# A change to a kernel

A Trainium2 kernel in Tile. Each change is traced through the code before it is run; then its result is given, and at the end why.

## The inputs

From the reference program:

~~~python
D_MODEL = 1024
BATCH = 1
SEQ = 256
DEPTH = 1
CHUNK = 64
GMLP_BLOCK = 128
GMLP_GROUPS = 4
GMLP_WIDTH = D_MODEL
GMLP_GROUP_DIM = GMLP_WIDTH // GMLP_GROUPS
SB_HEADS = 16
SB_HEAD_DIM = 64
SB_WIDTH = SB_HEADS * SB_HEAD_DIM
SB_QBLOCK = 128
D_FF = 2816
N_BRANCHES = 2
D_IN = 2 * GMLP_WIDTH + 3 * SB_WIDTH + N_BRANCHES * D_MODEL
EPS = 1e-6
DEPTH_2 = 2
N_HEADS = 16
HEAD_DIM = D_MODEL // N_HEADS
D_FF_2 = 4 * D_MODEL
N_A_LAYERS = DEPTH_2 // 2
N_B_LAYERS = DEPTH_2 - N_A_LAYERS
MOBA_BLOCK = 256
MOBA_TOPK = 3
MOBA_Q_CHUNK = 16
FOX_Q_BLOCK = 128
RMS_EPS = 1e-6
NEG_INF = -1e30
_drawn_inputs = setup_inputs
def setup_inputs(seed=0):
    out = dict(first_inputs(seed))
    for name, value in second_inputs(seed + 1).items():
        if name != "x":
            out[name + "_2"] = value
    return out
def setup_inputs(seed=0):
    import zlib
    import numpy as np
    out = dict(_drawn_inputs(seed))
    spreads = {}
    factors = {'b_gate': 5.164,
     'gmlp_ln_g': 4.17,
     'gmlp_ln_b': 3.738,
     'ff2_norm': 2.975,
     'attn_norm_2': 8.0,
     'kv_norm_2': 8.0,
     'mlp_norm_2': 3.553,
     'final_norm_2': 2.854}
    for name, (base, spread) in spreads.items():
        noise = np.random.default_rng([zlib.crc32(name.encode()), seed]).standard_normal(out[name].shape)
        drawn = base * np.exp(spread * noise) if base else spread * noise
        out[name] = __import__('jax').numpy.asarray(drawn.astype(out[name].dtype))
    for name, factor in factors.items():
        out[name] = (out[name] * factor).astype(out[name].dtype)
    return out
~~~

## The kernel

This version passes the check below.

~~~python
from contextlib import ExitStack
import concourse.bass as bass
import concourse.tile as tile
from concourse import mybir
from concourse._compat import with_exitstack
F32 = mybir.dt.float32
F32R = mybir.dt.float32r
BF = mybir.dt.bfloat16
I32 = mybir.dt.int32
AF = mybir.ActivationFunctionType
OP = mybir.AluOpType
AX = mybir.AxisListType
D = 1024
T = 256
DFF = 2816
DFF2 = 4096
EPS = 1e-6
NEG = -1e30
RAW = 6
HI = 5
LO = 4
class Group:
    def __init__(self, ring, srcs, ktiles, xin, tok=False, stagger=False):
        self.ring, self.srcs, self.ktiles, self.xin = ring, srcs, ktiles, xin
        self.tok, self.stagger = tok, stagger
        self.width = sum(c for _, _, c in srcs)
        self.banks = self.width // 256
        self.kph = 1024 // self.width
        self.ps = None
@with_exitstack
def decoder_kernel(
    ctx: ExitStack,
    tc: tile.TileContext,
    x, ff1_norm, ff1_w_gate, ff1_w_up, ff1_w_down, mix_norm, w_in, b_gate, gmlp_ln_g, gmlp_ln_b,
    gmlp_w_s, gmlp_b_s, w_branch_a, w_branch_b, w_out, ff2_norm, ff2_w_gate, ff2_w_up,
    ff2_w_down, final_norm, attn_norm_2, moba_w_qkv_2, fox_w_q_2, w_o_2, kv_norm_2, w_kv_2,
    w_f_2, b_f_2, mlp_norm_2, w_up_2, w_down_2, final_norm_2,
    out,
):
    nc = tc.nc
    V, S, PE = nc.vector, nc.scalar, nc.tensor
    consts = ctx.enter_context(tc.tile_pool(name="consts", bufs=1))
    raws = ctx.enter_context(tc.tile_pool(name="raws", bufs=RAW))
    whis = ctx.enter_context(tc.tile_pool(name="whis", bufs=HI))
    wlos = ctx.enter_context(tc.tile_pool(name="wlos", bufs=LO))
    big = ctx.enter_context(tc.tile_pool(name="big", bufs=1))
    tmps = ctx.enter_context(tc.tile_pool(name="tmps", bufs=9))
    smalls = ctx.enter_context(tc.tile_pool(name="smalls", bufs=4))
    psum = ctx.enter_context(tc.tile_pool(name="psum", bufs=4, space=bass.MemoryType.PSUM))
    ctx.enter_context(tc.manual_schedule())
    def slot(i, shape, dt=F32, name="slot"):
        return big.tile(shape, dt, name=f"{name}{i}", tag=f"s{i}")
    def temp(dt=F32, name="tmp"):
        return tmps.tile([128, 768], dt, name=name, tag="tmp")
    def bank(ring):
        return psum.tile([128, 512], F32, name=f"ps{ring}", tag=f"ps{ring}")
    def raw32(ap):
        return ap.bitcast(F32)
    def v2(ap):
        return ap.rearrange("p (a b) -> p a b", a=2)
    def bc2(ap):
        return ap[:, None, :].to_broadcast([128, 2, T])
    halves, units, events, before = [], [], {}, {}
    def at(u, fn, *a):
        events.setdefault(int(u), []).append((fn, a))
    def pre(u, fn, *a):
        before.setdefault(int(u), []).append((fn, a))
    def add(g):
        g.u0 = len(units)
        hs = []
        for k0 in range(0, g.ktiles, g.kph):
            hs.append(len(halves))
            halves.append((g, k0))
        n = len(hs) - (2 if g.stagger else 0)
        units.extend((g, [h]) for h in hs[:n])
        if g.stagger:
            units.append((g, hs[n:]))
        g.u1 = len(units) - 1
        return g
    raw_t, hi_t, lo_t = {}, {}, {}
    state = {"hi": 0, "lo": 0, "dma": 0}
    def issue_dma():
        h = state["dma"]
        if h >= len(halves):
            return
        state["dma"] += 1
        g, k0 = halves[h]
        t = raws.tile([128, g.kph, g.width], F32, name="raw", tag="raw")
        raw_t[h] = t
        off = 0
        for ap, c0, cols in g.srcs:
            ld = ap.shape[1]
            nc.sync.dma_start(
                t[:, :, off:off + cols],
                bass.AP(tensor=ap.tensor, offset=ap.offset + k0 * 128 * ld + c0,
                        ap=[[ld, 128], [128 * ld, g.kph], [1, cols]]))
            off += cols
    def split_hi(n):
        while state["hi"] <= min(n, len(halves) - 1):
            h = state["hi"]
            state["hi"] += 1
            hi_t[h] = whis.tile([128, 1024], F32R, name="whi", tag="whi")
            S.activation(hi_t[h], raw_t[h].rearrange("p k c -> p (k c)"), AF.Copy)
    def split_lo(n):
        while state["lo"] <= min(n, len(halves) - 1):
            h = state["lo"]
            state["lo"] += 1
            lo_t[h] = wlos.tile([128, 1024], F32R, name="wlo", tag="wlo")
            V.tensor_sub(lo_t[h], raw_t.pop(h).rearrange("p k c -> p (k c)"), raw32(hi_t[h]))
            issue_dma()
    def unit_mm(u):
        g, hs = units[u]
        if g.ps is None:
            g.ps = [bank(g.ring) for _ in range(g.banks)]
            g.started = [False] * g.banks
        seq = [(h, kl) for h in hs for kl in range(g.kph)]
        def mm(b, dst, lhsT, rhs, stop):
            PE.matmul(dst, lhsT, rhs, start=not g.started[b], stop=stop, skip_group_check=True)
            g.started[b] = True
        def ws(h, kl, b):
            k = halves[h][1] + kl
            last = k == g.ktiles - 1
            for j in range(2):
                nt = 2 * b + j
                col = kl * g.width + nt * 128
                wh, wl = hi_t[h][:, col:col + 128], lo_t[h][:, col:col + 128]
                xh, xl = g.xin(k, nt)
                dst = g.ps[b][:, j * T:(j + 1) * T]
                mm(b, dst, wh, xh, False)
                mm(b, dst, wh, xl, False)
                mm(b, dst, wl, xh, last and j == 1)
        def tsm(h, kl, tok):
            k = halves[h][1] + kl
            last = k == g.ktiles - 1
            nch = g.width // 512
            xh, xl = g.xin(k, 0)
            xh, xl = xh[:, tok * 128:(tok + 1) * 128], xl[:, tok * 128:(tok + 1) * 128]
            for ch in range(nch):
                col = kl * g.width + ch * 512
                b = tok * nch + ch
                mm(b, g.ps[b], xh, hi_t[h][:, col:col + 512], False)
                mm(b, g.ps[b], xh, lo_t[h][:, col:col + 512], False)
            for ch in range(nch):
                col = kl * g.width + ch * 512
                b = tok * nch + ch
                mm(b, g.ps[b], xl, hi_t[h][:, col:col + 512], last)
        fn, n = (tsm, 2) if g.tok else (ws, g.banks)
        if len(hs) > 1:
            for b in range(n):
                for h, kl in seq:
                    fn(h, kl, b)
        else:
            for h, kl in seq:
                for b in range(n):
                    fn(h, kl, b)
    jp = consts.tile([128, 128], I32)
    nc.gpsimd.iota(jp, pattern=[[1, 128]], base=0, channel_multiplier=-1)
    ident = consts.tile([128, 128], F32)
    V.tensor_scalar(ident, jp, 0.0, None, op0=OP.is_equal)
    x_in = slot(0, [128, 2, D], name="xin")
    gains = consts.tile([128, 128], F32)
    V.memset(gains, 0.0)
    gains0 = tmps.tile([128, 768], F32, name="gains0", tag="tmp")
    V.memset(gains0[:, :128], 0.0)
    def rows(ap, r, n, dst=gains):
        S.dma_start(dst[r:r + n, :128], bass.AP(tensor=ap.tensor, offset=ap.offset, ap=[[128, n], [1, 128]]))
    for t in range(2):
        for hf in range(2):
            nc.sync.dma_start(
                x_in[:, t, hf * 512:(hf + 1) * 512],
                bass.AP(tensor=x.tensor, offset=x.offset + t * 128 * D + hf * 512, ap=[[D, 128], [1, 512]]))
    rows(ff1_norm, 0, 8, gains0)
    G_FF1, G_MIX, G_FF2, G_FIN, G_AT, G_KV, G_MLP, G_BG = 0, 8, 16, 24, 32, 48, 56, 72
    rows(mix_norm, G_MIX, 8)
    rows(ff2_norm, G_FF2, 8)
    rows(final_norm, G_FIN, 8)
    rows(attn_norm_2, G_AT, 16)
    rows(kv_norm_2, G_KV, 8)
    rows(mlp_norm_2, G_MLP, 16)
    rows(b_gate, G_BG, 16)
    bs_bc = consts.tile([128, 4, 128], F32)
    w_s = consts.tile([128, 4, 128], F32)
    wf_raw = consts.tile([128, 8, 16], F32)
    bf_col = consts.tile([16, 1], F32)
    S.dma_start(w_s, bass.AP(tensor=gmlp_w_s.tensor, offset=gmlp_w_s.offset,
                             ap=[[128, 128], [128 * 128, 4], [1, 128]]))
    S.dma_start(bs_bc, bass.AP(tensor=gmlp_b_s.tensor, offset=gmlp_b_s.offset,
                               ap=[[0, 128], [128, 4], [1, 128]]))
    S.dma_start(wf_raw, bass.AP(tensor=w_f_2.tensor, offset=w_f_2.offset,
                                ap=[[16, 128], [128 * 16, 8], [1, 16]]))
    S.dma_start(bf_col, bass.AP(tensor=b_f_2.tensor, offset=b_f_2.offset, ap=[[1, 16], [1, 1]]))
    gcol = consts.tile([128, 128], F32)
    gfa = consts.tile([128, 8], F32)
    ones = consts.tile([128, 128], F32)
    V.memset(ones, 1.0)
    eps = consts.tile([128, 1], F32)
    V.memset(eps, EPS)
    one = ones[:, 0:1]
    zero = consts.tile([128, 1], F32)
    V.memset(zero, 0.0)
    xT = consts.tile([128, 8, T], F32)
    identb = consts.tile([128, 128], BF)
    maskS = consts.tile([128, 2, 128], BF)
    tri = consts.tile([128, 128], F32R)
    nones = consts.tile([128, 128], F32R)
    dist = consts.tile([128, 384], F32)
    maskA = consts.tile([128, 384], F32)
    wmT = consts.tile([128, 4, 128], F32)
    def late_consts():
        V.tensor_copy(identb, ident)
        for j in range(2):
            V.tensor_scalar(maskS[:, j, :], jp, 0.0, NEG, op0=OP.is_le, op1=OP.mult)
        V.tensor_scalar(tri, jp, 0.0, -1.0, op0=OP.is_le, op1=OP.mult)
        V.tensor_scalar(nones, ones, -1.0, None, op0=OP.mult)
        V.tensor_scalar(dist[:, 256:384], jp, -1.0, None, op0=OP.mult)
        V.tensor_copy(dist[:, 128:256], dist[:, 256:384])
        V.tensor_scalar(dist[:, 0:128], dist[:, 256:384], 128.0, None, op0=OP.add)
        V.memset(maskA[:, 0:128], 0.0)
        V.tensor_scalar(maskA[:, 128:256], jp, 0.0, NEG, op0=OP.is_gt, op1=OP.mult)
        V.tensor_scalar(maskA[:, 256:384], jp, 0.0, NEG, op0=OP.is_gt, op1=OP.mult)
    def w_s_prep(ring):
        p = bank(ring)
        for g in range(4):
            PE.transpose(p[:, g * 128:(g + 1) * 128], w_s[:, g, :], ident)
        V.tensor_copy(wmT, p.rearrange("p (g t) -> p g t", g=4))
        V.memset(wmT[64:128, :, 0:64], 0.0)
    def hn_tiles():
        return (big.tile([128, 8, T], F32R, name="hnh", tag="hnh"),
                big.tile([128, 8, T], F32R, name="hnl", tag="hnl"))
    def scaled(dst, src, cols, k):
        hh, hl = dst
        S.activation(hh[:, k, :], src, AF.Copy, scale=cols[:, k:k + 1])
        V.scalar_tensor_tensor(hl[:, k, :], src, cols[:, k:k + 1], raw32(hh[:, k, :]),
                               op0=OP.mult, op1=OP.subtract)
    def split(hi, lo, src):
        S.activation(hi, src, AF.Copy)
        V.tensor_sub(lo, src, raw32(hi))
    def resid(g, alpha, outs, banks):
        for b in banks:
            xb = xT[:, 2 * b:2 * b + 2, :]
            V.scalar_tensor_tensor(xb, v2(g.ps[b]), alpha, xb, op0=OP.mult, op1=OP.add)
            for k in (2 * b, 2 * b + 1):
                for (hh, _), cols in outs:
                    S.activation(hh[:, k, :], xT[:, k, :], AF.Copy, scale=cols[:, k:k + 1])
        for b in banks:
            for k in (2 * b, 2 * b + 1):
                for (hh, hl), cols in outs:
                    V.scalar_tensor_tensor(hl[:, k, :], xT[:, k, :], cols[:, k:k + 1], raw32(hh[:, k, :]),
                                           op0=OP.mult, op1=OP.subtract)
    R = {}
    def squares(cols=None):
        sq = []
        for b in range(4):
            t = temp(name="sq")
            if cols is None:
                S.activation(v2(t[:, :512]), xT[:, 2 * b:2 * b + 2, :], AF.Square)
            else:
                for j in range(2):
                    k = 2 * b + j
                    S.activation(t[:, j * T:(j + 1) * T], xT[:, k, :], AF.Square, scale=cols[:, k:k + 1])
            sq.append(t[:, :512])
        return sq
    def add_up(acc, sq):
        V.tensor_add(sq[0], sq[0], sq[1])
        V.tensor_add(sq[2], sq[2], sq[3])
        V.tensor_add(sq[0], sq[0], sq[2])
        V.tensor_add(acc, sq[0][:, :T], sq[0][:, T:])
    def norm_at(u, ring, two=False, cols=False):
        n = 512 if two else T
        def a():
            R["sq"] = squares()
            R["acc"] = smalls.tile([128, 2, T], F32, name="acc", tag="acc", bufs=1)
        def b():
            add_up(R["acc"][:, 0, :], R["sq"])
            if two:
                R["sq"] = squares(gcol[:, G_FIN:G_FIN + 8])
        def b2():
            add_up(R["acc"][:, 1, :], R["sq"])
        def c():
            p = bank(ring)
            R["p"] = p
            PE.matmul(p[:, :n], ones, R["acc"].rearrange("p a t -> p (a t)")[:, :n], start=True, stop=True)
            r = smalls.tile([128, T], F32, name="rstd", tag="rstd", bufs=2)
            S.activation(r, p[:, :T], AF.Sqrt, bias=eps, scale=1.0 / D)
            R["r"] = r
        def d():
            r = R["r"]
            V.reciprocal(r, r)
            if two:
                r2 = smalls.tile([128, T], F32, name="rstd2", tag="rstd", bufs=2)
                V.tensor_mul(r2, r, r)
                V.tensor_mul(r2, r2, R["p"][:, T:])
                S.activation(r2, r2, AF.Sqrt, bias=eps, scale=1.0 / D)
                R["r2"] = r2
            else:
                e(r)
        def d2():
            r, r2 = R["r"], R["r2"]
            V.reciprocal(r2, r2)
            V.tensor_mul(r2, r2, r)
            e(r2)
        def d3(ks):
            for k in ks:
                V.scalar_tensor_tensor(xT[:, k, :], xT[:, k, :], gcol[:, G_FIN + k:G_FIN + k + 1], R["r"],
                                       op0=OP.mult, op1=OP.mult)
        def e(r):
            R["bc"] = r
            if cols:
                rq = smalls.tile([128, T], F32, name="rq", tag="rq", bufs=1)
                V.tensor_scalar(rq, r, 0.125, None, op0=OP.mult)
                R["q"] = rq
        def f():
            r = R["bc"]
            p = bank(ring)
            for t in range(2):
                PE.transpose(p[:, t * 128:(t + 1) * 128], r[:, t * 128:(t + 1) * 128], ident)
            rc = smalls.tile([128, 2], F32, name="rcol", tag="rcol", bufs=2)
            V.tensor_copy(rc, p[:, :T].rearrange("p (t c) -> p t c", t=2)[:, :, 0])
            R["col"] = rc
        at(u + 1, a)
        at(u + 2, b)
        if two:
            at(u + 3, b2)
        v = u + 4 if two else u + 3
        at(v, c)
        at(v + 1, d)
        if two:
            at(v + 2, d2)
            for i in range(4):
                at(v + 3 + i, d3, (2 * i, 2 * i + 1))
            v += 1
        if cols:
            at(v + 2, f)
    def colsof(base, i=0):
        return gcol[:, base + 8 * i:base + 8 * i + 8]
    A, B = "A", "B"
    cur = {}
    def hn_in(k, nt):
        return cur["hn"][0][:, k, :], cur["hn"][1][:, k, :]
    def fixed_in(name):
        def f(k, nt):
            h, l = cur[name]
            assert (id(h), k) in ready, (name, k)
            return h[k // 8][:, k % 8, :], l[k // 8][:, k % 8, :]
        return f
    ready = set()
    def hidden(name, his, los):
        def mk():
            cur[name] = ([slot(i, [128, 8, T], F32R, name=name + "h") for i in his],
                         [slot(i, [128, 8, T], F32R, name=name + "l") for i in los])
        return mk
    def hid(name, nt):
        h, l = cur[name]
        return h[nt // 8][:, nt % 8:nt % 8 + 2, :], l[nt // 8][:, nt % 8:nt % 8 + 2, :]
    def put_hidden(u, name, nt, src, fin=None):
        hv, lv = hid(name, nt)
        def lo():
            V.tensor_sub(lv, src, raw32(hv))
            ready.update((id(cur[name][0]), nt + j) for j in range(2))
        S.activation(hv, src, AF.Copy)
        pre(u + 1, lo)
    def swiglu_evac(u, g, n0, bg, bu, name):
        r = bc2(R["bc"])
        t, w = temp(name="gt"), temp(name="ut")
        tv, uv = v2(t[:, :512]), v2(w[:, :512])
        V.tensor_mul(tv, v2(g.ps[bg]), r)
        V.tensor_mul(uv, v2(g.ps[bu]), r)
        S.activation(tv, tv, AF.Silu)
        def b():
            V.tensor_mul(uv, uv, tv)
            put_hidden(u + 1, name, n0, uv)
        pre(u + 1, b)
    def ffn(ring, name, wg, wu, wd, his, los):
        other = {A: B, B: A}
        r, first = ring, None
        for i in range(6):
            c0 = 512 * i
            w = min(512, DFF - c0)
            g = add(Group(r, [(wg, c0, w), (wu, c0, w)], 8, hn_in))
            if first is None:
                first = g
                at(g.u0, hidden(name, his, los))
                norm_at(g.u0, other[r])
            nb = g.banks // 2
            for b in range(nb):
                at(g.u1 + b, swiglu_evac, g.u1 + b, g, 4 * i + 2 * b, b, nb + b, name)
            r = other[r]
        return add(Group(r, [(wd, 0, D)], DFF // 128, fixed_in(name), stagger=True))
    g1, u1, d1 = ff1_w_gate[0], ff1_w_up[0], ff1_w_down[0]
    ff1 = ffn(A, "ffa", g1, u1, d1, (1, 2, 3), (4, 5, 6))
    def resid_to(g, alpha, bases):
        def f():
            outs = []
            cur["hn"] = hn_tiles()
            outs.append((cur["hn"], bases[0]()))
            if len(bases) > 1:
                cur["hn2"] = (slot(6, [128, 8, T], F32R, name="kvh"), slot(7, [128, 8, T], F32R, name="kvl"))
                outs.append((cur["hn2"], bases[1]()))
            resid(g, alpha, outs, (0, 1))
            at(g.u1 + 1, resid, g, alpha, outs, (2, 3))
        at(g.u1, f)
    resid_to(ff1, 0.5, [lambda: colsof(G_MIX)])
    win = w_in[0]
    gates = [add(Group((B, A)[i], [(win, 5120 + i * D, D)], 8, hn_in)) for i in range(2)]
    norm_at(gates[0].u0, A, cols=True)
    at(gates[0].u0 + 1, late_consts)
    at(gates[0].u0 + 1, w_s_prep, A)
    lnp = {}
    def ln_load():
        lnp["t"] = slot(2, [128, 2, D], name="lnp")
        for i, ap in enumerate((gmlp_ln_g, gmlp_ln_b)):
            S.dma_start(lnp["t"][:, i, :], bass.AP(tensor=ap.tensor, offset=ap.offset, ap=[[0, 128], [1, D]]))
    at(gates[0].u0 + 3, ln_load)
    def gate_evac(g, i, b):
        if b == 0:
            cur["gate", i] = slot((0, 7)[i], [128, 8, T], name="gate")
        t = temp(name="gl")
        V.tensor_mul(v2(t[:, :512]), v2(g.ps[b]), bc2(R["bc"]))
        for j in range(2):
            nt = 2 * b + j
            S.activation(cur["gate", i][:, nt, :], t[:, j * T:(j + 1) * T], AF.Sigmoid,
                         bias=gcol[:, G_BG + 8 * i + nt:G_BG + 8 * i + nt + 1])
    for i, g in enumerate(gates):
        for b in range(4):
            at(g.u1 + (b + 1) // 2, gate_evac, g, i, b)
    gv = add(Group(B, [(win, D, D)], 8, hn_in, tok=True))
    gu = add(Group(A, [(win, 0, D)], 8, hn_in))
    def gv_evac(b):
        if b == 0:
            cur["gv"] = slot(8, [128, 2, D], name="gv")
        t, ch = divmod(b, 2)
        S.activation(cur["gv"][:, t, ch * 512:(ch + 1) * 512], gv.ps[b], AF.Gelu, scale=R["col"][:, t:t + 1])
    def gu_evac(b):
        if b == 0:
            cur["u"] = slot(1, [128, 8, T], name="u")
        t = temp(name="ul")
        V.tensor_mul(v2(t[:, :512]), v2(gu.ps[b]), bc2(R["bc"]))
        S.activation(cur["u"][:, 2 * b:2 * b + 2, :], v2(t[:, :512]), AF.Gelu)
    def ln_stats():
        mv = smalls.tile([128, 8, 2], F32, name="mv", tag="mv", bufs=1)
        for i in range(8):
            t, g = divmod(i, 4)
            st = smalls.tile([128, 6], F32, name="st", tag="st", bufs=4)
            V.bn_stats(st, cur["gv"][:, t, g * 256:(g + 1) * 256])
            V.bn_aggr(mv[:, i, :], st)
        rs = smalls.tile([128, 8], F32, name="lnr", tag="lnr", bufs=1)
        S.activation(rs, mv[:, :, 1], AF.Sqrt, bias=eps, scale=1.0)
        V.reciprocal(rs, rs)
        lnp["mv"], lnp["rs"] = mv, rs
    def ln_apply(hf, t):
        for g in (2 * hf, 2 * hf + 1):
            i = 4 * t + g
            xg = cur["gv"][:, t, g * 256:(g + 1) * 256]
            V.tensor_scalar(xg, xg, lnp["mv"][:, i, 0:1], lnp["rs"][:, i:i + 1],
                            op0=OP.subtract, op1=OP.mult)
        c = slice(hf * 512, (hf + 1) * 512)
        xt = cur["gv"][:, t, c]
        V.tensor_mul(xt, xt, lnp["t"][:, 0, c])
        V.tensor_add(xt, xt, lnp["t"][:, 1, c])
    def spatial_pe(b):
        p = bank(A)
        cur["sp", b] = p
        for j in range(2):
            ct = 2 * b + j
            for n in range(2):
                PE.matmul(p[:, (2 * j + n) * 128:(2 * j + n + 1) * 128],
                          cur["gv"][:, n, ct * 128:(ct + 1) * 128], wmT[:, b, :], start=True, stop=True)
    def spatial_evac(b):
        if b == 0:
            cur["ya"] = (slot(3, [128, 8, T], F32R, name="yah"), slot(4, [128, 8, T], F32R, name="yal"))
        t = temp(name="sm")
        V.tensor_add(t[:, :512].rearrange("p (a b) -> p a b", a=4),
                     cur["sp", b].rearrange("p (a b) -> p a b", a=4),
                     bs_bc[:, b, None, :].to_broadcast([128, 4, 128]))
        V.tensor_mul(v2(t[:, :512]), v2(t[:, :512]), cur["u"][:, 2 * b:2 * b + 2, :])
        split(cur["ya"][0][:, 2 * b:2 * b + 2, :], cur["ya"][1][:, 2 * b:2 * b + 2, :], v2(t[:, :512]))
    for b in range(4):
        at(gv.u1 + (b + 1) // 2, gv_evac, b)
        at(gu.u1 + (b + 1) // 2, gu_evac, b)
    pre(gu.u1 + 3, ln_stats)
    for i in range(4):
        pre(gu.u1 + 4 + i, ln_apply, i // 2, i % 2)
    for b in range(4):
        at(gu.u1 + 6 + b // 2 * 2, spatial_pe, b)
        pre(gu.u1 + 7 + b // 2 * 2, spatial_evac, b)
    def qk_evac(u, g, gi, slots):
        qk = slot(slots[gi % 2], [128, 4, 2, T], F32R, name="qk")
        ts = []
        cur.pop(("qk", gi), None)
        for i in range(2):
            t = v2(temp(name="qkt")[:, :512])
            V.tensor_mul(t, v2(g.ps[i]), bc2(R["q"] if i == 0 else R["bc"]))
            S.activation(qk[:, 2 * i], t, AF.Copy)
            ts.append(t)
        def b():
            for i in range(2):
                V.tensor_sub(qk[:, 2 * i + 1], ts[i], raw32(qk[:, 2 * i]))
            cur["qk", gi] = qk
        pre(u + 1, b)
    def v_evac(g, ch, s):
        if ch == 0:
            cur["v"] = slot(s, [128, 2, D], name="v")
        for t in range(2):
            S.activation(cur["v"][:, t, ch * 512:(ch + 1) * 512], g.ps[t], AF.Copy, scale=R["col"][:, t:t + 1])
    def qkv_groups(ring, wq, q0, wk, k0, wv, v0, kin, slots, vslot, wait=0):
        def xin(k, nt):
            return hn_in(k, nt) if nt < 2 else kin(k, nt)
        qs = []
        def qk(gi):
            g = add(Group(ring, [(wq, q0 + 256 * gi, 256), (wk, k0 + 256 * gi, 256)], 8, xin))
            g.ev = max(g.u1, qs[0].u0 + wait + gi if qs else g.u0 + wait)
            at(g.ev, qk_evac, g.ev, g, gi, slots)
            qs.append(g)
        def vg(ch):
            g = add(Group(ring, [(wv, v0 + 512 * ch, 512)], 8, kin, tok=True))
            at(g.u1, v_evac, g, ch, vslot)
            vs.append(g)
        vs = []
        qk(0)
        qk(1)
        vg(0)
        qk(2)
        vg(1)
        qk(3)
        return qs, vs
    def pair_units(qs, vs, step, lag, first=1):
        us = []
        for p in range(8):
            u = max(qs[p // 2].ev + 1, vs[p // 4].u1 + 1 - lag, qs[0].u0 + first)
            if us:
                u = max(u, us[-1] + step)
            us.append(u)
        return us
    def qk_of(p):
        qk = cur["qk", p // 2]
        return [qk[:, i, p % 2, :] for i in range(4)]
    def pv(u, p, w, O, name):
        vv = cur["v"]
        for h in range(2):
            c = (2 * p + h) * 64
            PE.matmul(O[64 * h:64 * h + 64, 0:256], vv[:, 0, c:c + 64], w[:, h * 384:h * 384 + 256],
                      start=True, stop=False, skip_group_check=True)
        for h in range(2):
            c = (2 * p + h) * 64
            PE.matmul(O[64 * h:64 * h + 64, 128:256], vv[:, 1, c:c + 64], w[:, h * 384 + 256:h * 384 + 384],
                      start=False, stop=True, skip_group_check=True)
        oh, ol = cur[name]
        S.activation(oh[0][:, p, :], O[:, 0:256], AF.Copy)
        V.tensor_sub(ol[0][:, p, :], O[:, 0:256], raw32(oh[0][:, p, :]))
        ready.add((id(oh), p))
    def scores(banks, c, n, left, right, cl, cr, start):
        for i, j in ((0, 0), (0, 1), (1, 0)):
            for h in range(2):
                rw = slice(64 * h, 64 * h + 64)
                PE.matmul(banks[h][:, c:c + n], left[i][rw, cl:cl + 128], right[j][rw, cr:cr + n],
                          start=start and i + j == 0, stop=i == 1, skip_group_check=True)
    sb = {}
    def stick_1(ring, p):
        qh, ql, kh, kl = qk_of(p)
        hb = [bank(ring), bank(ring)]
        sb[p] = hb
        scores(hb, 0, 256, (kh, kl), (qh, ql), 0, 0, True)
        scores(hb, 256, 128, (kh, kl), (qh, ql), 128, 128, False)
        a = temp(name="za")
        for h in range(2):
            PE.matmul(v2(hb[h])[:, :, 0:128], identb, maskS, start=False, stop=True, skip_group_check=True)
            V.tensor_scalar(a[:, h * 384:h * 384 + 384], hb[h][:, :384], 30.0, None, op0=OP.min)
        sb[p, "a"] = a
    def stick_2(p):
        a = sb[p, "a"]
        S.activation(a, a, AF.Exp)
        S.activation(a, a, AF.Ln, bias=one)
    def stick_2b(p):
        hb = sb[p]
        a = sb[p, "a"]
        for h in range(2):
            ah = a[:, h * 384:h * 384 + 384]
            V.tensor_max(ah, hb[h][:, :384], ah)
        h, l = temp(F32R, name="sph"), temp(F32R, name="spl")
        S.activation(h, a, AF.Copy)
        sb[p, "s"] = (h, l)
    def stick_2c(p):
        h, l = sb[p, "s"]
        V.tensor_sub(l, sb[p, "a"], raw32(h))
    def stick_3(p):
        hb = sb[p]
        w = temp(name="sw")
        for h in range(2):
            o = h * 384
            for i, s in enumerate(sb[p, "s"]):
                PE.matmul(hb[h][:, :384], tri, s[:, o:o + 384], start=False, stop=False, skip_group_check=True)
            for i, s in enumerate(sb[p, "s"]):
                PE.matmul(hb[h][:, 128:256], nones, s[:, o + 256:o + 384], start=False, stop=i == 1,
                          skip_group_check=True)
            S.activation(w[:, o:o + 384], hb[h][:, :384], AF.Exp)
        sb[p, "w"] = w
    def stick_4(u, p):
        pv(u, p, sb[p, "w"], sb[p][0], "yb")
    qs, vs = qkv_groups(B, win, 2048, win, 3072, win, 4096, hn_in, (6, 8), 5)
    at(qs[0].u1, hidden("yb", (1,), (2,)))
    brA = [add(Group(B, [(w_branch_a[0], 512 * i, 512)], 8,
                     lambda k, nt: (cur["ya"][0][:, k, :], cur["ya"][1][:, k, :]))) for i in range(2)]
    brB = add(Group(B, [(w_branch_b[0], 0, D)], 8, fixed_in("yb"), stagger=True))
    pus = pair_units(qs, vs, 3, 3, 10)
    at(pus[0], S.preload_act_table_set, "natural_log_exp_and_others")
    for p, u in enumerate(pus):
        at(u, stick_1, A, p)
        at(u, stick_2, p)
        pre(u + 1, stick_2b, p)
        pre(u + 2, stick_2c, p)
        at(u + 3, stick_3, p)
        at(u + 4, stick_4, u + 4, p)
    def brA_evac(g, i, b):
        n0 = 4 * i + 2 * b
        ga = cur["gate", 0][:, n0:n0 + 2, :]
        V.tensor_mul(ga, ga, v2(g.ps[b]))
    for i, g in enumerate(brA):
        for b in range(2):
            at(g.u1, brA_evac, g, i, b)
    def brB_evac():
        cur["mg"] = ([slot(3, [128, 8, T], F32R, name="mgh")], [slot(4, [128, 8, T], F32R, name="mgl")])
        ts = []
        def lo(b):
            V.tensor_sub(hid("mg", 2 * b)[1], ts[b], raw32(hid("mg", 2 * b)[0]))
            ready.update((id(cur["mg"][0]), 2 * b + j) for j in range(2))
        for b in range(4):
            tv = v2(temp(name="mt")[:, :512])
            V.tensor_mul(tv, cur["gate", 1][:, 2 * b:2 * b + 2, :], v2(brB.ps[b]))
            if b:
                lo(b - 1)
            V.tensor_add(tv, tv, cur["gate", 0][:, 2 * b:2 * b + 2, :])
            S.activation(hid("mg", 2 * b)[0], tv, AF.Copy)
            ts.append(tv)
        lo(3)
    at(brB.u1, brB_evac)
    wout = add(Group(A, [(w_out[0], 0, D)], 8, fixed_in("mg"), stagger=True))
    resid_to(wout, 1.0, [lambda: colsof(G_FF2)])
    ff2 = ffn(B, "ffb", ff2_w_gate[0], ff2_w_up[0], ff2_w_down[0], (5, 6, 7), (8, 0, 1))
    resid_to(ff2, 0.5, [lambda: gfa])
    def soft_0(p, bias):
        sb[p, "b"] = [temp(name="bt") for _ in range(2)]
        for h in range(2):
            bias(2 * p + h, sb[p, "b"][h])
    def soft_1(ring, p):
        qh, ql, kh, kl = qk_of(p)
        hb = [bank(ring), bank(ring)]
        sb[p] = hb
        scores(hb, 0, 256, (qh, ql), (kh, kl), 128, 0, True)
        scores(hb, 256, 128, (qh, ql), (kh, kl), 0, 0, False)
        s = temp(name="sc")
        mx = smalls.tile([128, 4], F32, name="mx", tag="mx", bufs=3)
        for h in range(2):
            bt = sb[p, "b"][h]
            for j, (a, b) in enumerate(((0, 256), (256, 384))):
                V.tensor_tensor_reduce(s[:, h * 384 + a:h * 384 + b], hb[h][:, a:b], bt[:, a:b], scale=1.0,
                                       scalar=-3e38, op0=OP.add, op1=OP.max,
                                       accum_out=mx[:, 2 * h + j:2 * h + j + 1])
        V.tensor_scalar(mx, mx, -1.0, None, op0=OP.mult)
        sb[p, "s"] = (s, mx)
    def soft_2(p):
        s, mx = sb[p, "s"]
        sm = smalls.tile([128, 4], F32, name="sm", tag="smx", bufs=3)
        V.memset(sm, 0.0)
        cols = ((0, 256), (256, 384), (384, 640), (640, 768))
        for i, (a, b) in enumerate(cols):
            S.activation(s[:, a:b], s[:, a:b], AF.Exp, bias=mx[:, i:i + 1], accum_out=sm[:, i:i + 1])
        sb[p, "m"] = sm
    def soft_2b(p):
        s, sm = sb[p, "s"][0], sb[p, "m"]
        V.reciprocal(sm, sm)
        for i, (a, b) in enumerate(((0, 256), (256, 384), (384, 640), (640, 768))):
            V.tensor_scalar(s[:, a:b], s[:, a:b], sm[:, i:i + 1], None, op0=OP.mult)
    def soft_3(p):
        hb = sb[p]
        s = sb[p, "s"][0]
        w = temp(name="pw")
        for h in range(2):
            o = h * 384
            PE.transpose(hb[h][:, 0:128], s[:, o + 256:o + 384], ident)
            PE.transpose(hb[h][:, 128:256], s[:, o:o + 128], ident)
            PE.transpose(hb[h][:, 256:384], s[:, o + 128:o + 256], ident)
        S.activation(w[:, :384], hb[0][:, :384], AF.Copy)
        V.tensor_copy(w[:, 384:], hb[1][:, :384])
        sb[p, "w"] = w
    def soft_4(u, p, name):
        pv(u, p, sb[p, "w"], sb[p][0], name)
    slopes = [2.0 ** (-8.0 * (i + 1) / 16) for i in range(16)]
    def moba_bias(h, bt):
        V.scalar_tensor_tensor(bt[:, :384], dist, -slopes[h], maskA, op0=OP.mult, op1=OP.add)
    def fox_bias(h, bt):
        ncb = cur["ncb"][h // 8][:, h % 8, :]
        ct = cur["ct"]
        V.scalar_tensor_tensor(bt[:, :256], ncb, ct[:, 1, h:h + 1], maskA[:, :256], op0=OP.add, op1=OP.add)
        V.scalar_tensor_tensor(bt[:, 256:384], ncb[:, :128], ct[:, 0, h:h + 1], maskA[:, 256:],
                               op0=OP.add, op1=OP.add)
    def soft_attention(qs, vs, ring, name, bias, first):
        for p, u in enumerate(pair_units(qs, vs, 2, 2, first)):
            pre(u, soft_0, p, bias)
            at(u, soft_1, ring, p)
            at(u, soft_2, p)
            pre(u + 1, soft_2b, p)
            at(u + 2, soft_3, p)
            at(u + 3, soft_4, u + 3, p, name)
    def mlp(ring, name, w, his, los):
        other = {A: B, B: A}
        r = ring
        for i in range(4):
            g = add(Group(r, [(w, D * i, D)], 8, hn_in))
            if i == 0:
                at(g.u0, hidden(name, his, los))
                norm_at(g.u0, other[r])
            def evac(g=g, i=i, b=0):
                t = temp(name="rl")
                tv = v2(t[:, :512])
                V.scalar_tensor_tensor(tv, v2(g.ps[b]), 0.0, bc2(R["bc"]), op0=OP.max, op1=OP.mult)
                S.activation(tv, tv, AF.Square)
                pre(g.u1 + b + 1, put_hidden, g.u1 + b + 1, name, 8 * i + 2 * b, tv)
            for b in range(4):
                at(g.u1 + b, evac, g, i, b)
            r = other[r]
        return r
    wqkv = moba_w_qkv_2[0]
    qs, vs = qkv_groups(A, wqkv, 0, wqkv, D, wqkv, 2 * D, hn_in, (3, 4), 2, wait=7)
    norm_at(qs[0].u0, B, two=True, cols=True)
    at(qs[0].u1, hidden("oa", (5,), (6,)))
    wo = add(Group(A, [(w_o_2[0], 0, D)], 8, fixed_in("oa"), stagger=True))
    soft_attention(qs, vs, B, "oa", moba_bias, 8)
    resid_to(wo, 1.0, [lambda: colsof(G_MLP)])
    r = mlp(B, "ma", w_up_2[0], (7, 8, 0, 1), (2, 3, 4, 5))
    dn = add(Group(r, [(w_down_2[0], 0, D)], 32, fixed_in("ma"), stagger=True))
    resid_to(dn, 1.0, [lambda: colsof(G_AT, 1), lambda: colsof(G_KV)])
    def kv_in(k, nt):
        return cur["hn2"][0][:, k, :], cur["hn2"][1][:, k, :]
    qs, vs = qkv_groups(A, fox_w_q_2[0], 0, w_kv_2, 0, w_kv_2, D, kv_in, (0, 1), 8, wait=5)
    norm_at(qs[0].u0, B, cols=True)
    fx = {}
    def fox_f0():
        fx["wf"] = wf = slot(2, [128, 2, 8, 128], F32R, name="wf")
        nc.gpsimd.memset(raw32(wf), 0.0)
        split(wf[:, 0, :, 0:16], wf[:, 1, :, 0:16], wf_raw)
        fx["sel"] = sel = slot(3, [128, 16, 128], F32R, name="sel")
        V.tensor_copy(sel, ident[:, 0:16, None].to_broadcast([128, 16, 128]))
    def fox_f1():
        wf = fx["wf"]
        p = bank(B)
        for k in range(8):
            h, l = kv_in(k, 0)
            PE.matmul(p[:, :T], wf[:, 0, k, :], h, start=k == 0, stop=False, skip_group_check=True)
            PE.matmul(p[:, :T], wf[:, 0, k, :], l, start=False, stop=False, skip_group_check=True)
            PE.matmul(p[:, :T], wf[:, 1, k, :], h, start=False, stop=k == 7, skip_group_check=True)
        fx["p"] = p
    def fox_f2():
        f = temp(name="f")
        a = temp(name="fa")
        V.memset(f[:16, :128], 0.0)
        V.memset(a[:16, :128], 0.0)
        fv, av = f[:16, 128:384], a[:16, 128:384]
        V.tensor_mul(fv, fx["p"][:16, :T], R["bc"][:16, :])
        V.tensor_scalar(fv, fv, bf_col[:, 0:1], None, op0=OP.add)
        V.tensor_scalar(av, fv, -30.0, None, op0=OP.max)
        S.activation(av, av, AF.Exp, scale=-1.0)
        S.activation(av, av, AF.Ln, bias=one[:16])
        fx["f"] = (f, a)
    def fox_f2b():
        f, a = fx["f"]
        fv, av = f[:16, 128:384], a[:16, 128:384]
        V.scalar_tensor_tensor(fv, av, -1.0, fv, op0=OP.mult, op1=OP.min)
        src, dst = f, a
        n = 1
        while n < T:
            V.tensor_add(dst[:16, 128:384], src[:16, 128:384], src[:16, 128 - n:384 - n])
            src, dst = dst, src
            n *= 2
        fx["c"] = src[:16, 128:384]
    def fox_f3():
        fx["cpad"] = cpad = temp(name="cpad")
        V.memset(cpad[:, :512], 0.0)
        V.tensor_copy(cpad[:16, :T], fx["c"])
        V.tensor_scalar(cpad[:16, T:512], cpad[:16, :T], -1.0, None, op0=OP.mult)
        ch, cl = temp(F32R, name="cph"), temp(F32R, name="cpl")
        split(ch[:, :T], cl[:, :T], cpad[:, T:512])
        fx["cc"] = (fx["sel"], ch, cl)
    def fox_f3b():
        cpad = fx["cpad"]
        p = bank(B)
        for t in range(2):
            PE.transpose(p[:, t * 128:(t + 1) * 128], cpad[:, t * 128:(t + 1) * 128], ident)
        ct = smalls.tile([128, 2, 16], F32, name="ct", tag="ct", bufs=1)
        V.tensor_copy(ct, p[:, :T].rearrange("p (t c) -> p t c", t=2)[:, :, 0:16])
        cur["ct"] = ct
        cur["ncb"] = [slot(4, [128, 8, T], name="ncb"), slot(5, [128, 8, T], name="ncb")]
    def fox_f4(j):
        sel, ch, cl = fx["cc"]
        for b in range(2 * j, 2 * j + 2):
            p = bank(B)
            for i in range(2):
                h = 2 * b + i
                for c, s in enumerate((ch, cl)):
                    PE.matmul(p[:, i * T:(i + 1) * T], sel[:, h, :], s[:, :T], start=c == 0, stop=c == 1,
                              skip_group_check=True)
            dst = cur["ncb"][b // 4][:, 2 * b % 8:2 * b % 8 + 2, :]
            if b % 2:
                V.tensor_copy(dst, v2(p))
            else:
                S.activation(dst, v2(p), AF.Copy)
    u = qs[0].u0
    at(u, fox_f0)
    at(u + 2, fox_f1)
    at(u + 5, S.preload_act_table_set, "natural_log_exp_and_others")
    at(u + 5, fox_f2)
    pre(u + 7, fox_f2b)
    pre(u + 8, fox_f3)
    at(u + 8, fox_f3b)
    for j in range(4):
        at(u + 9 + j, fox_f4, j)
    at(u + 11, hidden("ob", (2,), (3,)))
    wo = add(Group(A, [(w_o_2[1], 0, D)], 8, fixed_in("ob"), stagger=True))
    soft_attention(qs, vs, B, "ob", fox_bias, 12)
    resid_to(wo, 1.0, [lambda: colsof(G_MLP, 1)])
    r = mlp(B, "mb", w_up_2[1], (8, 0, 1, 4), (5, 6, 7, 3))
    last = add(Group(r, [(w_down_2[1], 0, D)], 32, fixed_in("mb"), tok=True, stagger=True))
    fin = {}
    def x_back():
        fin["x"] = slot(2, [128, 2, D], name="xtok")
        fin["g"] = big.tile([128, D], F32, name="fing", tag="hnh")
        fin["sq"] = big.tile([128, D], F32, name="finsq", tag="hnl")
        S.dma_start(fin["g"], bass.AP(tensor=final_norm_2.tensor, offset=final_norm_2.offset,
                                      ap=[[0, 128], [1, D]]))
        for b in range(4):
            t, hf = divmod(b, 2)
            p = bank(A)
            for k in range(4):
                PE.transpose(p[:, k * 128:(k + 1) * 128], xT[:, hf * 4 + k, t * 128:(t + 1) * 128], ident)
            V.tensor_copy(fin["x"][:, t, hf * 512:(hf + 1) * 512], p)
    at(last.u0 + 6, x_back)
    def finish():
        for t in range(2):
            ss = smalls.tile([128, 2], F32, name="ss", tag="ss", bufs=2)
            V.memset(ss, 0.0)
            xt = fin["x"][:, t, :]
            for hf in range(2):
                xh = xt[:, hf * 512:(hf + 1) * 512]
                V.tensor_add(xh, xh, last.ps[2 * t + hf])
                S.activation(fin["sq"][:, hf * 512:(hf + 1) * 512], xh, AF.Square, accum_out=ss[:, hf:hf + 1])
            r = smalls.tile([128, 1], F32, name="fr", tag="fr", bufs=2)
            V.tensor_add(r, ss[:, 0:1], ss[:, 1:2])
            S.activation(r, r, AF.Sqrt, bias=eps, scale=1.0 / D)
            V.reciprocal(r, r)
            for hf in range(2):
                xh = xt[:, hf * 512:(hf + 1) * 512]
                V.scalar_tensor_tensor(xh, xh, r, fin["g"][:, hf * 512:(hf + 1) * 512], op0=OP.mult, op1=OP.mult)
                (nc.sync if hf else S).dma_start(
                    bass.AP(tensor=out.tensor, offset=out.offset + t * 128 * D + hf * 512,
                            ap=[[D, 128], [1, 512]]), xh)
    at(last.u1, finish)
    for _ in range(RAW):
        issue_dma()
    p = bank(A)
    PE.transpose(p[:, :128], gains0[:, :128], ident)
    V.tensor_copy(gcol[:, 0:8], p[:, 0:8])
    cur["hn"] = hn_tiles()
    xps = []
    for b in range(4):
        p = bank(B)
        xps.append(p)
        for j in range(2):
            k = 2 * b + j
            for t in range(2):
                PE.transpose(p[:, j * T + t * 128:j * T + (t + 1) * 128], x_in[:, t, k * 128:(k + 1) * 128], ident)
        for j in range(2):
            S.activation(cur["hn"][0][:, 2 * b + j, :], p[:, j * T:(j + 1) * T], AF.Copy,
                         scale=gcol[:, 2 * b + j:2 * b + j + 1])
        if b == 0:
            split_hi(0)
        for j in range(2):
            k = 2 * b + j
            V.scalar_tensor_tensor(cur["hn"][1][:, k, :], p[:, j * T:(j + 1) * T], gcol[:, k:k + 1],
                                   raw32(cur["hn"][0][:, k, :]), op0=OP.mult, op1=OP.subtract)
        if b == 0:
            split_lo(0)
    def x_keep():
        for b in range(4):
            if b % 2:
                V.tensor_copy(xT[:, 2 * b:2 * b + 2, :], v2(xps[b]))
            else:
                S.activation(xT[:, 2 * b:2 * b + 2, :], v2(xps[b]), AF.Copy)
    events.setdefault(0, []).insert(0, (x_keep, ()))
    def all_gains():
        p = bank(B)
        PE.transpose(p[:, :128], gains, ident)
        V.tensor_copy(gcol[:, 8:128], p[:, 8:128])
        V.tensor_mul(gfa, gcol[:, G_FIN:G_FIN + 8], gcol[:, G_AT:G_AT + 8])
    at(4, all_gains)
    for u in range(len(units)):
        for fn, a in before.get(u, []):
            fn(*a)
        split_hi(units[u][1][0] + HI - 2)
        split_lo(units[u][1][0] + LO - 2)
        unit_mm(u)
        for fn, a in events.get(u, []):
            fn(*a)
    for u in sorted(events):
        assert u < len(units), u
_INS = [
    "x", "ff1_norm", "ff1_w_gate", "ff1_w_up", "ff1_w_down", "mix_norm", "w_in", "b_gate", "gmlp_ln_g",
    "gmlp_ln_b", "gmlp_w_s", "gmlp_b_s", "w_branch_a", "w_branch_b", "w_out", "ff2_norm", "ff2_w_gate",
    "ff2_w_up", "ff2_w_down", "final_norm", "attn_norm_2", "moba_w_qkv_2", "fox_w_q_2", "w_o_2",
    "kv_norm_2", "w_kv_2", "w_f_2", "b_f_2", "mlp_norm_2", "w_up_2", "w_down_2", "final_norm_2",
]
_OUTS = [((1, 256, 1024), "float32")]
def kernel(**inputs):
    import numpy as _np
    import concourse.bacc as _bacc
    import concourse.tile as _tile
    from concourse import mybir as _mybir
    from concourse.bass_utils import run_bass_kernel_spmd as _run
    nc = _bacc.Bacc("TRN2", target_bir_lowering=False, num_devices=1)
    arrays, args = {}, []
    for name in _INS:
        a = _np.ascontiguousarray(inputs[name])
        arrays[f"in_{name}_dram"] = a
        args.append(nc.dram_tensor(f"in_{name}_dram", a.shape, _mybir.dt.from_np(a.dtype), kind="ExternalInput").ap())
    for i, (shape, dtype) in enumerate(_OUTS):
        dt = _mybir.dt.from_np(_np.dtype(dtype))
        args.append(nc.dram_tensor(f"out_{i}_dram", shape, dt, kind="ExternalOutput").ap())
    with _tile.TileContext(nc) as tc:
        decoder_kernel(tc, *args)
    r = _run(nc, [arrays], core_ids=[0])
    got = tuple(r.results[0][f"out_{i}_dram"] for i in range(len(_OUTS)))
    return got[0]
~~~

## The check

Each version is built for the chip and then run in the instruction-level simulator with its race detector on. The run must end, and the outputs must be finite and agree with the reference within bounds. A version can fail by a data race, a semaphore race, a deadlock, NaN or inf, wrong values, a read of memory that it has not written, or a refusal by the build. The simulator fills memory that was never written with NaN and refuses most reads of bytes that still belong to an earlier tile. Tile gives a tile its slot at its first write; tiles of one tag take their slots in the order in which the code first writes them, while other ready work may be reordered; a deadlock over slots is found when the kernel is built. The race detector takes semaphore waits and drains, with what follows from them, as order. Queue order serves between TensorE's matmuls and transposes, except in the row-tile case below; on another engine it does not order a compute instruction's write after an earlier compute instruction's read, whatever the distance. It also counts as data races, when nothing orders them, two engines on one PSUM bank and 32-partition quadrant, reads included; two matmuls from different row tiles of one tiling mode into one bank and quadrant; and two Pool instructions in which different Q7 cores both read or both write the same 16 partitions, the cores being counted from each operand's start partition. A wait on an engine's compute instruction covers its earlier compute instructions. Most reads of SBUF or PSUM bytes last written under another tensor's name are refused, padding included.

## Change 1, to the kernel above

~~~diff
--- before.py
+++ after.py
@@ -153,6 +153,8 @@
             for h, kl in seq:
                 for b in range(n):
                     fn(h, kl, b)
+    gains0 = tmps.tile([128, 768], F32, name="gains0", tag="tmp")
+    V.memset(gains0[:, :128], 0.0)
     jp = consts.tile([128, 128], I32)
     nc.gpsimd.iota(jp, pattern=[[1, 128]], base=0, channel_multiplier=-1)
     ident = consts.tile([128, 128], F32)
@@ -160,10 +162,8 @@
     x_in = slot(0, [128, 2, D], name="xin")
     gains = consts.tile([128, 128], F32)
     V.memset(gains, 0.0)
-    gains0 = tmps.tile([128, 768], F32, name="gains0", tag="tmp")
-    V.memset(gains0[:, :128], 0.0)
     def rows(ap, r, n, dst=gains):
-        S.dma_start(dst[r:r + n, :128], bass.AP(tensor=ap.tensor, offset=ap.offset, ap=[[128, n], [1, 128]]))
+        nc.sync.dma_start(dst[r:r + n, :128], bass.AP(tensor=ap.tensor, offset=ap.offset, ap=[[128, n], [1, 128]]))
     for t in range(2):
         for hf in range(2):
             nc.sync.dma_start(
@@ -171,24 +171,24 @@
                 bass.AP(tensor=x.tensor, offset=x.offset + t * 128 * D + hf * 512, ap=[[D, 128], [1, 512]]))
     rows(ff1_norm, 0, 8, gains0)
     G_FF1, G_MIX, G_FF2, G_FIN, G_AT, G_KV, G_MLP, G_BG = 0, 8, 16, 24, 32, 48, 56, 72
-    rows(mix_norm, G_MIX, 8)
-    rows(ff2_norm, G_FF2, 8)
-    rows(final_norm, G_FIN, 8)
-    rows(attn_norm_2, G_AT, 16)
-    rows(kv_norm_2, G_KV, 8)
-    rows(mlp_norm_2, G_MLP, 16)
-    rows(b_gate, G_BG, 16)
     bs_bc = consts.tile([128, 4, 128], F32)
     w_s = consts.tile([128, 4, 128], F32)
     wf_raw = consts.tile([128, 8, 16], F32)
     bf_col = consts.tile([16, 1], F32)
-    S.dma_start(w_s, bass.AP(tensor=gmlp_w_s.tensor, offset=gmlp_w_s.offset,
-                             ap=[[128, 128], [128 * 128, 4], [1, 128]]))
-    S.dma_start(bs_bc, bass.AP(tensor=gmlp_b_s.tensor, offset=gmlp_b_s.offset,
-                               ap=[[0, 128], [128, 4], [1, 128]]))
-    S.dma_start(wf_raw, bass.AP(tensor=w_f_2.tensor, offset=w_f_2.offset,
-                                ap=[[16, 128], [128 * 16, 8], [1, 16]]))
-    S.dma_start(bf_col, bass.AP(tensor=b_f_2.tensor, offset=b_f_2.offset, ap=[[1, 16], [1, 1]]))
+    def load_consts():
+        rows(mix_norm, G_MIX, 8)
+        rows(ff2_norm, G_FF2, 8)
+        rows(final_norm, G_FIN, 8)
+        rows(attn_norm_2, G_AT, 16)
+        rows(kv_norm_2, G_KV, 8)
+        rows(mlp_norm_2, G_MLP, 16)
+        rows(b_gate, G_BG, 16)
+        for dst, ap, pat in (
+                (w_s, gmlp_w_s, [[128, 128], [128 * 128, 4], [1, 128]]),
+                (bs_bc, gmlp_b_s, [[0, 128], [128, 4], [1, 128]]),
+                (wf_raw, w_f_2, [[16, 128], [128 * 16, 8], [1, 16]]),
+                (bf_col, b_f_2, [[1, 16], [1, 1]])):
+            nc.sync.dma_start(dst, bass.AP(tensor=ap.tensor, offset=ap.offset, ap=pat))
     gcol = consts.tile([128, 128], F32)
     gfa = consts.tile([128, 8], F32)
     ones = consts.tile([128, 128], F32)
@@ -855,6 +855,7 @@
     at(last.u1, finish)
     for _ in range(RAW):
         issue_dma()
+    S.preload_act_table(AF.Copy)
     p = bank(A)
     PE.transpose(p[:, :128], gains0[:, :128], ident)
     V.tensor_copy(gcol[:, 0:8], p[:, 0:8])
@@ -890,7 +891,8 @@
         PE.transpose(p[:, :128], gains, ident)
         V.tensor_copy(gcol[:, 8:128], p[:, 8:128])
         V.tensor_mul(gfa, gcol[:, G_FIN:G_FIN + 8], gcol[:, G_AT:G_AT + 8])
-    at(4, all_gains)
+    at(1, load_consts)
+    at(6, all_gains)
     for u in range(len(units)):
         for fn, a in before.get(u, []):
             fn(*a)
~~~

### Trace

1. The hunks, in order.
   - The `gains0` tile (pool `tmps`, tag `tmp`) and its memset move ahead of `jp`, the iota and `ident`.
   - `rows` now issues on `nc.sync` instead of `S`.
   - Seven `rows` calls into `gains`, and the loads of `w_s`, `bs_bc`, `wf_raw` and `bf_col`, move into `load_consts` on `nc.sync`.
   - `S.preload_act_table(AF.Copy)` is added after the first six `issue_dma()` calls.
   - `at(4, all_gains)` becomes `at(6, all_gains)`, and `at(1, load_consts)` is added before it.

2. `gains0`. Its first write was the first of tag `tmp` before, and it still is. The next writers of the tag are the `sq` temps in `squares()` at event 1, so with 9 buffers nothing wraps yet. Bytes written are rows 0..127, columns 0..127 by the memset, then rows 0..7 by the DMA. The transpose reads `gains0[:, :128]`, exactly the memset area. The WAW from VectorE memset to the SP DMA is a dependency that is tracked through the tile. The sync queue may hold at that wait, with `x_in` already issued and the raw loads behind it. Could the memset wait on those raw loads? It is the first VectorE instruction and has no input. No cycle arises.

3. `ident` and `jp`. The iota and the `is_equal` follow the new memset on different buffers. `ident` is still written before the first `PE.transpose`. This closes at once.

4. Legality of the loads on SP. They are plain fp32 to fp32 copies with the same patterns as before; the only repeated element is the source step of 0 in `bs_bc`, and the Trainium skill's DMA page allows a source to repeat while a destination may not. Neither cast nor accumulate is involved, so HWDGE from SP is as legal as from ACT. The destinations are `[128,4,128]`, `[128,4,128]`, `[128,8,16]` and `[16,1]`, matching their patterns.

5. Does the SP queue close a loop through `load_consts`? Six halves are issued first (0..5). The preamble's `split_lo(0)` issues half 6. Unit 0 calls `split_hi(3)` and `split_lo(2)`, issuing halves 7 and 8. Unit 1 calls `split_hi(4)` and `split_lo(3)`, issuing half 9. Half 9 reuses the raw buffer of half 3, whose last reader is the `V.tensor_sub` of half 3, traced just before that `issue_dma()`. That subtract needs `whi` of half 3 (fourth of 5 slots) and `wlo` (fourth of 4 slots), all fresh. So everything in front of `load_consts` on SP finishes without anything traced after unit 1. The eleven const DMAs then need only the memset of `gains`, which is early on VectorE. No cycle passes through them.

6. Later raw loads stand behind the const DMAs on SP. Half 10 is issued at unit 2. The const DMAs wait on nothing late, so half 10 is only delayed.

7. Who reads `gains` first? `all_gains` at event 6: `PE.transpose(p[:, :128], gains, ident)`. Its rows are written by the memset (all 128) and by DMAs into 8..31, 32..55, 56..71 and 72..87; in detail `G_MIX` 8..15, `G_FF2` 16..23, `G_FIN` 24..31, `G_AT` 32..47, `G_KV` 48..55, `G_MLP` 56..71, `G_BG` 72..87. They do not overlap. `load_consts` is traced at event 1, before event 6, so the read is registered after the writes and waits for their completion. The memset of `gains` stays in its place. Rows 88..127 are zeros, never NaN.

8. Is `gcol[:, 8:128]` or `gfa` read before event 6 ends? Before the loop only `gcol[:, k:k+1]` for k 0..7 is used, and those are written by the `gains0` path. The first `norm_at(g.u0, other[r])` has `two` false, so `squares(gcol[...])` is not reached. The first group has 8 halves of kph 1, units 0..7; the six gate/up groups of `ffn` come before ff1's down projection, whose `u1` is the first `colsof(G_MIX)` use. That lies dozens of units beyond 6. `gfa` is used later still. No early read.

9. The same question for the other consts. `w_s` is read in `w_s_prep` at `gates[0].u0 + 1`; `bs_bc` in `spatial_evac`; `wf_raw` in `fox_f0`; `bf_col` in `fox_f2`. All are traced after event 1, since the whole first feed-forward comes before the gates. Every byte is written first, under the same name.

10. PSUM ring B. The four banks hold `xps[0..3]`. `x_keep` at event 0 reads all four. The norm's `c` at event 3 takes one of them, after the `xT` copies. `all_gains` now takes another at event 6 instead of at event 4. Before and after the change it is the next ring-B tile after the norm's, because group 1 (ring B) starts only at unit 8, with `g.ps` made in `unit_mm(8)`. Group 1 then takes the other two, the norm's bank and the `all_gains` bank. The last two are released by the Sqrt at event 3 and by the `tensor_copy` at event 6. Both are traced before unit 8, so no order flips. PE writes one tile while VectorE reads another bank, and Tile serialises same-bank pairs within a tile.

11. Could the PE stall at `all_gains` lock? The transpose waits for the const DMAs, and step 5 shows they need no PE instruction traced after event 1. It is a delay only.

12. Python scoping. `load_consts` uses `G_*`, `w_s` and the rest, all bound before it runs; `rows` keeps `dst=gains`. In the loop `dst, ap, pat` are local. `at` exists. Events 1 and 6 are below `len(units)`. Event 1 also holds the norm's `a`, which touches `xT`, `sq` and `acc`, none shared with `load_consts`.

13. `S.preload_act_table(AF.Copy)` takes no tensor. Its neighbours on ScalarE are the first activations, also Copy. The Trainium skill's ScalarE page says copy is in every set, and a back-end pass puts a load before every activation that needs one, so the later Sqrt and Silu do not depend on this line. The method's definition is not printed; the kernel uses the related `preload_act_table_set`. Nothing shown rules the call out.

14. Weighing. The moved reads are all preceded by their writes, the SP queue has no loop, and the PSUM ring order is unchanged. The riskiest new access is the PE read of `gains` at event 6 after the deferred SP loads; it is closed by `at(1, load_consts)` being traced before `at(6, all_gains)`. The remaining doubt is the unseen preload method. The forecast is that the version passes.

Verdict before the run: it passes the check (chance of passing: 91 in 100).

### Result

The version passed the check.

## Why change 1 passed

A near version deadlocked:

~~~text
DeadlockException: Deadlock detected!
Tile psB_595 (needed by I-596, InstMatmult from kernel.py::891) is waiting for a slot of tag 'psB' (without tag= or offset=, a tile's tag is its name) of pool 'psum' (bufs=4); all of that tag's slots are held by psB_496, psB_497, psB_498, psB_499.
Tile raw_603 (needed by I-604, InstDMACopy from kernel.py::93) is waiting for a slot of tag 'raw' (without tag= or offset=, a tile's tag is its name) of pool 'raws' (bufs=6); all of that tag's slots are held by raw_393, raw_424, raw_455, raw_493, raw_536, raw_568.
[cut]
~~~

From that version to this one:

~~~diff
--- before.py
+++ after.py
@@ -892,6 +892,6 @@
         V.tensor_copy(gcol[:, 8:128], p[:, 8:128])
         V.tensor_mul(gfa, gcol[:, G_FIN:G_FIN + 8], gcol[:, G_AT:G_AT + 8])
-    at(4, load_consts)
-    at(10, all_gains)
+    at(1, load_consts)
+    at(6, all_gains)
     for u in range(len(units)):
         for fn, a in before.get(u, []):
~~~

The place where this could most easily have broken is the ring B slot that `all_gains` asks for with `p = bank(B)`. The pool has `bufs=4` per tag. Tag `psB` is used by the four `xps` banks, then by the first norm's bank at event 3, then by `all_gains`.

The first group has 8 one-tile halves, so it fills units 0 to 7. The second group runs on ring B and makes its four banks in `unit_mm(8)`. It finishes accumulating at unit 15, and its evacuations are at events 15 and 16.

`at(6, all_gains)` comes before unit 8. The slot it needs is one of those freed by `x_keep` at event 0, and its own tile is read out by `V.tensor_copy(gcol[:, 8:128], p[:, 8:128])` before group 2 needs four slots.

The near version had `at(10, all_gains)`. Its message says `psB_595` waits while `psB_496` to `psB_499` hold every slot; these four are likely group 2's banks. They are released only after matmuls of units 11 to 15, which stand behind the blocked transpose on TensorE. The `raw_603` wait is likely the same stall reaching the weight stream.

The rule is the code's four slots and tracing order, with the message confirming it. The `gains` read is also ordered, because `load_consts` is traced at event 1.

The trace in hindsight. The forecast was right. Step 10 decided it: it counted ring B as `xps`, norm, `all_gains`, then the four banks at unit 8, and noted that both earlier tiles are released before unit 8. 

Step 14 gave the `gains` read as the riskiest access; the near run shows that the slot position was the tighter limit. Step 10 had already closed it.

Step 13 rested on `preload_act_table`, whose definition is not printed; the pass settles that the build and simulator accept it. The pass also bears out steps 5 and 11, that the loads moved to the SP queue close no loop. It settles nothing about the chip.

To carry over. When a helper that takes a PSUM slot is moved to a later unit, list the tiles of that tag in tracing order. Check that it does not land inside a group that holds all four slots and whose remaining matmuls come after it on TensorE.
